# A change to a kernel

A Trainium2 kernel in raw Bass. Each change is traced through the code before it is run; then its result is given, and at the end why.

## The inputs

From the reference program:

~~~python
D_MODEL = 1024
BATCH = 1
SEQ = 512
DEPTH = 1
D_INNER = 2 * D_MODEL
D_ATTN = D_INNER // 2
D_SSM = D_INNER - D_ATTN
SB_HEAD_DIM = 64
SB_HEADS = D_ATTN // SB_HEAD_DIM
SSM_HEAD_DIM = 64
SSM_HEADS = D_SSM // SSM_HEAD_DIM
SSM_GROUPS = 2
SSM_STATE = 128
CONV_WIDTH = 4
SSD_CHUNK = 128
Q_BLOCK = 128
NORM_EPS = 1e-6
D_XBC = D_SSM + 2 * SSM_GROUPS * SSM_STATE
D_PROJ = 4 * D_ATTN + D_XBC + SSM_HEADS + D_SSM
DT_MIN = 1e-3
DT_MAX = 1e-1
DEPTH_2 = 2
N_MIXERS = 2
RWKV_HEAD = 64
RWKV_HEADS = D_MODEL // RWKV_HEAD
DECAY_LORA = 64
AAA_LORA = 64
MV_LORA = 32
GATE_LORA = 160
GN_EPS = 64e-5
N_RWKV_BRANCHES = 6
ATT_HEADS = 16
QK_HEAD = 64
V_HEAD = 64
Q_LORA = 256
KV_LORA = 128
IDX_HEADS = 8
IDX_DIM = 64
TOPK_MAX = 256
DSA_IN = Q_LORA + KV_LORA + IDX_DIM + IDX_HEADS
REL_BUCKETS = 32
REL_MAX_DIST = 128
D_FF = 2816
CONV_W = 3
DN_ALPHA = (2 * DEPTH_2) ** 0.25
DN_BETA = (8 * DEPTH_2) ** -0.25
LN_EPS = 1e-5
_drawn_inputs = setup_inputs
def setup_inputs(seed=0):
    out = dict(first_inputs(seed))
    for name, value in second_inputs(seed + 1).items():
        if name != "x":
            out[name + "_2"] = value
    return out
def setup_inputs(seed=0):
    import zlib
    import numpy as np
    out = dict(_drawn_inputs(seed))
    spreads = {}
    factors = {'conv_b': 6.389,
     'd_skip': 3.56,
     'rwkv_w1_2': 4.648,
     'rwkv_w2_2': 4.692,
     'rwkv_a0_2': 5.624,
     'rwkv_k_k_2': 8.0,
     'rwkv_k_a_2': 4.902,
     'rwkv_lnx_g_2': 8.0,
     'rwkv_lnx_b_2': 8.0,
     'dsa_q_norm_g_2': 8.0,
     'dsa_kv_norm_g_2': 8.0,
     'dsa_kidx_g_2': 8.0,
     'dsa_kidx_b_2': 8.0,
     'ffn_conv_b_2': 6.081}
    for name, (base, spread) in spreads.items():
        noise = np.random.default_rng([zlib.crc32(name.encode()), seed]).standard_normal(out[name].shape)
        drawn = base * np.exp(spread * noise) if base else spread * noise
        out[name] = jnp.asarray(drawn.astype(out[name].dtype))
    for name, factor in factors.items():
        out[name] = (out[name] * factor).astype(out[name].dtype)
    return out
~~~

## The kernel

This version passes the check below. Parts that the changes do not touch are left out, as marked.

~~~python
import numpy as np
import concourse.bass as bass
from concourse import mybir
from contextlib import ExitStack
P = 128
T = 512
D = 1024
KT = D // P
NB = T // P
HD = 64
H = D // HD
D_SSM = 1024
# ... lines 13 to 27 left out
SB_N = 1280
# ... lines 29 to 33 left out
COL_AT = {}
_n = 0
for _name, _w in COLS:
    COL_AT[_name] = _n
    _n += _w
N_COLS = _n
MATS = ["ident", "ones", "head_ones", "lt", "le", "gt", "neg_ge", "neg_ones", "flip", "neg_after", "lt_le64", "first64", "pairs64_0",
        "pairs64_1", "pairs64_2", "ident64"]
MAT_AT = {m: i for i, m in enumerate(MATS)}
# ... lines 43 to 55 left out
    return np.concatenate([np.asarray(out[m], np.float32) for m in MATS], axis=1)
# ... lines 57 to 75 left out
def program(nc, A, out, stop=None, dump=None):
# ... lines 77 to 85 left out
    def sem(name):
        section.append(nc.alloc_semaphore(name))
        return section[-1]
# ... lines 89 to 92 left out
    with ctx:
        F = [sb(f"act{i}", [P, KT, T]) for i in range(5)]
        ring = sb("weight_ring", [P, RING, CHUNK])
        cols = sb("cols", [P, N_COLS])
        squares = sb("squares", [P, len(MATS) * P])
        small = sb("small", [P, 256])
        mod = sb("mod", [P, 24])
        stat = sb("stat", [P, 2, T])
# ... lines 101 to 117 left out
        PS = ctx.enter_context(nc.psum_tensor("banks", [P, 8, T], f32))
        late = sb("late", [P, SB_N])
        aux = sb("aux", [P, 3584])
        ctx.callback(give_up, 0)
        restore("first")
        def col(name, i):
            return cols[:, COL_AT[name] + i:COL_AT[name] + i + 1]
        def mat(name):
            return squares[:, MAT_AT[name] * P:MAT_AT[name] * P + P]
        def mat4(name):
            return mat(name).unsqueeze(1).to_broadcast([P, 4, P])
        plan = []
        def planned(array, n_tiles, k_tiles, n_cols=P):
            for n in n_tiles:
# ... lines 132 to 141 stand in the diff
        planned(A["w_out"], range(16), 8)
        planned(A["w_rkv"], range(24), 8)
        planned(A["w_w1"], range(1), 8, 64)
        planned(A["w_a1"], range(1), 8, 64)
        planned(A["w_g1"], range(2), 8, 80)
        planned(A["w_o"], range(8), 8)
        planned(A["up0"], [i + j * FT for i in range(FT) for j in range(2)], 8)
        planned(A["down0"], range(FT), 8)
        planned(A["d_in"], range(4), 8)
        planned(A["d_widx"], range(1), 8, 8)
        planned(A["d_uq"], range(8), 2)
        planned(A["d_qidx"], range(4), 2)
        planned(A["d_wo"], range(8), 8)
# ... lines 155 to 157 left out
        weight_used = nc.alloc_semaphore("weight_used")
        stored = nc.alloc_semaphore("out_stored")
        at = {"issued": 0, "used": 0, "ahead": 0}
        def next_chunk(pe):
            i = at["used"]
            pe.wait_ge(weight_loaded[i % RING], 16 * (i // RING + 1))
            at["used"] += 1
            at["ahead"] = max(0, at["ahead"] - 1)
            return ring[:, i % RING, :]
# ... lines 167 to 169 left out
                def _(pe):
                    for p in programs:
                        p["tensor"](pe)
                @block.vector
                def _(dve):
                    for p in programs:
                        p["vector"](dve)
                @block.scalar
                def _(act):
                    for p in programs:
                        p["scalar"](act)
                @block.sync
                def _(sp):
                    stream(sp)
        def gemm_program(name, n_tiles, k_tiles, rhs, evac, n_cols=P, prepare=None, rhs_ready=None):
            per = -(-k_tiles // 8)
            first = at["used"] + at["ahead"]
            at["ahead"] += per * n_tiles
            names = list(evac)
            taken = {e: sem(name + "_taken_by_" + e) for e in names}
            who = lambda n: names[n % len(names)]
            nth = lambda n: n // len(names) + 1
            prepared = sem(name + "_prepared") if prepare else None
            def tensor(pe):
                for n in range(n_tiles):
                    if n >= 4:
                        pe.wait_ge(taken[who(n - 4)], nth(n - 4))
                    for k in range(k_tiles):
# ... lines 198 to 205 left out
                        if k % 8 == 7 or k == k_tiles - 1:
                            mm.then_inc(weight_used, 1)
            def run(e, eng):
                for n in range(n_tiles):
                    if who(n) == e:
                        eng.wait_ge(weight_used, first + per * (n + 1))
                        evac[e](eng, n, PS[0:n_cols, n % 4, :]).then_inc(taken[e], 1)
# ... lines 213 to 224 left out
        def split_program(name, k_tiles, rhs, evac, prepare=None, rhs_ready=None):
            x_high, x_low, w_high, w_low = open_split(name, 7, 2)
            first = at["used"] + at["ahead"]
            at["ahead"] += k_tiles
            (e, take), = evac.items()
            xh_made, xl_made, wh_made, wl_made, prepared, complete = (
                sem(f"{name}_{n}") for n in ("x_high", "x_low", "w_high", "w_low", "prepared", "complete"))
            def tensor(pe):
                for k in range(k_tiles):
# ... lines 234 to 244 left out
                    mm.then_inc(weight_used, 1)
            def take_all(eng):
                for n in range(8):
                    if n < 7:
                        eng.wait_ge(complete, n + 1)
                    else:
                        eng.wait_ge(weight_used, first + k_tiles)
                    take(eng, n, PS[:, n, :])
            def scalar(act):
                for k in range(k_tiles):
                    i = first + k
                    act.wait_ge(weight_loaded[i % RING], 16 * (i // RING + 1))
                    if k >= 2:
                        act.wait_ge(weight_used, i - 1)
                    nc.scalar.copy(w_high[:, k % 2, :], ring[:, i % RING, :]).then_inc(wh_made, 1)
# ... lines 260 to 263 left out
                    nc.scalar.copy(x_high[:, k % 2, :], rhs(k)).then_inc(xh_made, 1)
                if e == "act":
                    take_all(act)
            def vector(dve):
                if prepare:
                    prepare(0).then_inc(prepared, 1)
                for k in range(k_tiles):
# ... lines 271 to 273 left out
                    nc.vector.tensor_tensor(w_low[:, k % 2, :], ring[:, (first + k) % RING, :], w_high[:, k % 2, :].bitcast(f32), ALU.subtract).then_inc(wl_made, 1)
# ... lines 275 to 279 left out
        def split_chain(name, *jobs):
            x_high, x_low, w_high, w_low = open_split(name, 7, 2)
            first = at["used"] + at["ahead"]
# ... lines 283 to 285 left out
            xh_made, xl_made, wh_made, wl_made, prepared, complete, taken = (
                sem(f"{name}_{n}") for n in ("x_high", "x_low", "w_high", "w_low", "prepared", "complete", "taken"))
            n_prepared = [sum(1 for job, _ in steps[:s + 1] if job.get("prepare")) for s in range(len(steps))]
            def tensor(pe):
                for s, (job, k) in enumerate(steps):
# ... lines 291 to 310 left out
                    mm.then_inc(weight_used, 1)
            def take_all(eng, g):
                for n in range(8):
                    if n < 7:
                        eng.wait_ge(complete, 7 * g + n + 1)
                    else:
                        eng.wait_ge(weight_used, first + begins[g + 1])
                    jobs[g]["take"](eng, n, PS[:, n, :]).then_inc(taken, 1)
            def scalar(act):
                for s, (job, k) in enumerate(steps):
                    i = first + s
                    act.wait_ge(weight_loaded[i % RING], 16 * (i // RING + 1))
                    if s >= 2:
                        act.wait_ge(weight_used, i - 1)
                    nc.scalar.copy(w_high[:, s % 2, :], ring[:, i % RING, :]).then_inc(wh_made, 1)
# ... lines 326 to 329 left out
                    nc.scalar.copy(x_high[:, s % 2, :], job["rhs"](k)).then_inc(xh_made, 1)
# ... lines 331 to 335 left out
            def vector(dve):
# ... lines 337 to 343 left out
                for s, (job, k) in enumerate(steps):
                    prepare(s + 1)
                    dve.wait_ge(wh_made, s + 1)
                    nc.vector.tensor_tensor(w_low[:, s % 2, :], ring[:, (first + s) % RING, :], w_high[:, s % 2, :].bitcast(f32), ALU.subtract).then_inc(wl_made, 1)
# ... lines 348 to 358 left out
        def stream(sp):
            while at["issued"] < min(len(plan), at["used"] + RING):
                i = at["issued"]
                src, w = plan[i]
                if i >= RING:
                    sp.wait_ge(weight_used, i - RING + 1)
                sp.dma_start(ring[:, i % RING, 0:w], src).then_inc(weight_loaded[i % RING], 16)
                at["issued"] += 1
        def norm_program(name, x, n_tiles, n_channels, eps, gain, write, centered=False, bias=None, scratch=None, turn=0):
            summed, squared, eps_set, fixed = sem(name + "_summed"), sem(name + "_squared"), sem(name + "_eps_set"), sem(name + "_fixed")
            centred, rooted, scaled, shifted = sem(name + "_centred"), sem(name + "_rooted"), sem(name + "_scaled"), sem(name + "_shifted")
            sq = scratch
            means, squares_sum, root, eps_col = PS[:, 4 + 2 * turn, :], PS[:, 5 + 2 * turn, :], stat[:, turn, :], small[:, 250 + turn:251 + turn]
            sums = 1 if centered else 0
            def tensor(pe):
                if centered:
                    for i in range(n_tiles):
                        mm = nc.tensor.matmul(means, mat("ones"), x(i), start=i == 0, stop=i == n_tiles - 1)
                    mm.then_inc(summed, 1)
                for i in range(n_tiles):
                    pe.wait_ge(squared, i + 1)
                    mm = nc.tensor.matmul(squares_sum, mat("ones"), sq(i), start=i == 0, stop=i == n_tiles - 1)
                mm.then_inc(summed, 1)
            def scalar(act):
                for i in range(n_tiles):
                    if centered:
                        act.wait_ge(centred, i + 1)
                    nc.scalar.activation(sq(i), x(i), ACT.Square, scale=n_channels ** -0.5).then_inc(squared, 1)
                act.wait_ge(eps_set, 1)
                act.wait_ge(summed, sums + 1)
                nc.scalar.activation(root, squares_sum, ACT.Abs_reciprocal_sqrt, bias=eps_col).then_inc(rooted, 1)
                if bias is not None:
                    for i in range(n_tiles):
                        act.wait_ge(scaled, i + 1)
                        nc.scalar.activation(write(i), write(i), ACT.Identity, bias=bias(i)).then_inc(shifted, 1)
            def vector(dve):
                nc.vector.memset(eps_col, eps).then_inc(eps_set, 1)
                if centered:
                    dve.wait_ge(summed, 1)
                    for i in range(n_tiles):
                        nc.vector.scalar_tensor_tensor(out=x(i), in0=means, scalar=-1.0 / n_channels, in1=x(i),
                                                       op0=ALU.mult, op1=ALU.add).then_inc(centred, 1)
                dve.wait_ge(rooted, 1)
                fix = stat[:, 1 - turn, :]
                nc.vector.scalar_tensor_tensor(out=fix, in0=squares_sum, scalar=eps_col, in1=root, op0=ALU.add, op1=ALU.mult).then_inc(fixed, 1)
                dve.wait_ge(fixed, 1)
                nc.vector.scalar_tensor_tensor(out=fix, in0=fix, scalar=-0.5, in1=root, op0=ALU.mult, op1=ALU.mult).then_inc(fixed, 1)
                dve.wait_ge(fixed, 2)
                nc.vector.scalar_tensor_tensor(out=root, in0=fix, scalar=1.5, in1=root, op0=ALU.add, op1=ALU.mult).then_inc(fixed, 1)
                dve.wait_ge(fixed, 3)
                for i in range(n_tiles):
                    nc.vector.scalar_tensor_tensor(out=write(i), in0=x(i), scalar=gain(i), in1=root,
                                                   op0=ALU.mult, op1=ALU.mult).then_inc(scaled, 1)
            def written(pe, i):
                if bias is not None:
                    pe.wait_ge(shifted, i + 1)
                else:
                    pe.wait_ge(scaled, i + 1)
# ... lines 417 to 419 left out
        def loads(name, pairs):
            loaded = sem(name)
            with nc.Block() as block:
                @block.scalar
                def _(act):
                    for dst, src in pairs:
                        act.dma_start(dst, src).then_inc(loaded, 16)
                    act.wait_ge(loaded, 16 * len(pairs))
                @block.sync
                def _(sp):
                    stream(sp)
# ... lines 431 to 436 left out
        def checkpoint(name, ap=None):
            if stop == name:
                w = sem("dumped")
                with nc.Block() as block:
                    @block.sync
                    def _(sp):
                        sp.dma_start(dump, ap).then_inc(w, 16)
                        for i in range(RING):
                            sp.wait_ge(weight_loaded[i], 16 * len(range(i, at["issued"], RING)))
                        sp.wait_ge(w, 16)
                raise Stop
# ... lines 448 to 482 stand in the diff
                  dict(k_tiles=8, rhs=rows(h), ready=h_ready, by="act", take=lambda e, n, b: nc.scalar.mul(q[:, n, :], b, HD ** -0.5)),
                  dict(k_tiles=8, rhs=rows(h), by="act", take=copy_act(rows(k_))),
                  dict(k_tiles=8, rhs=rows(h), by="act", tokens=True, take=copy_act(lambda n: v_tok[:, n // 2, n % 2 * T:(n % 2 + 1) * T]))))
        restore("k")
        checkpoint("v", v[:, :, :])
        o = F[2]
# ... lines 489 to 491 left out
        third = lambda t, i: t[:, :, :].rearrange("p a b -> p (a b)")[:, i * SB_N:(i + 1) * SB_N]
        zs, soft, wts = [third(F[5], i) for i in range(3)], [third(F[6], i) for i in range(3)], [aux[:, 0:SB_N], aux[:, SB_N:2 * SB_N]]
        neg_ge_r, neg_ones_r, ident_r, late_r = (mats_r[:, i * P:(i + 1) * P] for i in range(4))
        zb = PS[:, 0:3, :].rearrange("p a b -> p (a b)")
        wb = PS[:, 3:6, :].rearrange("p a b -> p (a b)")
        z_ready, z_copied, size_ready, exped, logged = (sem("sb_" + n) for n in ("z_ready", "z_copied", "size", "exp_done", "log_done"))
# ... lines 498 to 503 stand in the diff
            @block.tensor
            def _(pe):
                def score(hh, dst, i):
                    nc.tensor.matmul(dst[:, SB_AT[i]:SB_AT[i] + SB_W[i]], head(k_, hh, i * P, (i + 1) * P),
                                     head(q, hh, i * P, T), start=i < 3, stop=False, skip_group_check=True)
                def hide_late(dst):
                    for i in range(NB):
                        mm = nc.tensor.matmul(dst[:, SB_AT[i]:SB_AT[i] + P], ident_r, late_r, start=False, stop=False, skip_group_check=True)
# ... lines 512 to 517 stand in the diff
                        for half in range(2):
                            mm = nc.tensor.matmul(PS[half * HD:(half + 1) * HD, 6 + p % 2, i * P:T],
                                                  v_tok[:, i, (2 * p + half) * HD:(2 * p + half + 1) * HD],
                                                  wts[half][:, SB_AT[i]:SB_AT[i] + SB_W[i]], start=i == 0, stop=i == NB - 1)
                    mm.then_inc(o_ready, 1)
                def sums(n):
                    pe.wait_ge(low_ready, n + 1)
                    for group in (range(1), range(1, NB)):
                        for part in (sp_high, sp_low):
                            for i in group:
                                for j in range(i, NB):
                                    mm = nc.tensor.matmul(wb[:, SB_AT[i] + (j - i) * P:SB_AT[i] + SB_W[i]], neg_ge_r if i == j else neg_ones_r,
                                                          part[:, n % 3, SB_AT[j]:SB_AT[j] + SB_W[j]], start=False, stop=False, skip_group_check=True)
# ... lines 531 to 538 left out
                for n in range(H):
                    if n + 3 < H:
                        pe.wait_ge(z_copied, n + 3)
                    for i in range(NB):
                        if n + 3 < H:
                            score(n + 3, zb, i)
                        if n and i < 2:
                            pe.wait_ge(w_exped, 2 * n - 1 + i)
                        score(n, wb, i)
# ... lines 548 to 553 stand in the diff
                products(H // 2 - 1)
            @block.vector
            def _(dve):
                def size(n):
                    dve.wait_ge(z_copied, n + 1)
                    if n >= 3:
                        dve.wait_ge(low_ready, n - 2)
                    nc.vector.scalar_tensor_tensor(out=soft[n % 3], in0=zs[n % 3], scalar=-1.0, in1=zs[n % 3], op0=ALU.mult, op1=ALU.min).then_inc(size_ready, 1)
                def softplus(n):
                    dve.wait_ge(logged, n + 1)
                    nc.vector.scalar_tensor_tensor(out=soft[n % 3], in0=zs[n % 3], scalar=0.0, in1=soft[n % 3], op0=ALU.max, op1=ALU.add).then_inc(soft_ready, 1)
                    dve.wait_ge(soft_ready, n + 1)
                    if n >= 3:
                        dve.wait_ge(w_ready, 2 * (n - 2))
# ... lines 568 to 573 stand in the diff
                nc.vector.tensor_copy(late_r, late[:, 0:P]).then_inc(mats_ready, 1)
                size(0)
                size(1)
                softplus(0)
                size(2)
                softplus(1)
                softplus(2)
                for n in range(H):
                    if n + 3 < H:
# ... lines 583 to 588 stand in the diff
            def _(act):
                def out_pair(p):
                    act.wait_ge(o_ready, p + 1)
                    nc.scalar.mul(o[:, p, :], PS[:, 6 + p % 2, :], EXP_UP).then_inc(o_taken, 1)
                def take_z(n):
                    act.wait_ge(z_ready, n + 1)
                    if n >= 3:
                        act.wait_ge(soft_ready, n - 2)
                    nc.scalar.copy(zs[n % 3], zb[:, 0:SB_N]).then_inc(z_copied, 1)
                def logs(n):
# ... lines 599 to 601 left out
                    nc.scalar.activation(soft[n % 3], soft[n % 3], ACT.Ln, bias=1.0, scale=EXP_UP).then_inc(logged, 1)
# ... lines 603 to 624 left out
            def _(sp):
                stream(sp)
        restore("after_sb")
        checkpoint("o", o[:, :, :])
        def conv_program(name, n_tiles, rhs, taps, w_col, b_col, dst, pair_out=None, split=None):
            first = at["used"] + at["ahead"]
            at["ahead"] += n_tiles
            step, silu_done = sem(name + "_step"), sem(name + "_silu")
            per_pair = 2 * taps + 1
            if split:
                x_high, x_low, w_high, w_low, x_src, x_ready = split
                xh_made, xl_made, wh_made, wl_made = (sem(f"{name}_{n}") for n in ("x_high", "x_low", "w_high", "w_low"))
            def high_of_weights(n):
                i = first + n
                nc.scalar.wait_ge(weight_loaded[i % RING], 16 * (i // RING + 1))
                if n >= 2:
                    nc.scalar.wait_ge(weight_used, i - 1)
                nc.scalar.copy(w_high[:, n % 2, :], ring[:, i % RING, :]).then_inc(wh_made, 1)
# ... lines 643 to 648 left out
            def tensor(pe):
                for n in range(n_tiles):
# ... lines 651 to 665 left out
                    mm.then_inc(weight_used, 1)
            def vector(dve):
# ... lines 668 to 673 left out
                for n in range(n_tiles):
                    dve.wait_ge(weight_used, first + n + 1)
                    if split and n + 2 < n_tiles:
                        low_of_weights(n + 2)
                    nc.vector.tensor_scalar(dst(n), PS[:, n % 4, :], w_col(n, taps - 1), b_col(n), ALU.mult, ALU.add).then_inc(step, 1)
                    for j in range(1, taps):
                        dve.wait_ge(step, steps(n) - taps + j)
                        nc.vector.scalar_tensor_tensor(out=dst(n)[:, j:], in0=PS[:, n % 4, 0:T - j], scalar=w_col(n, taps - 1 - j),
                                                       in1=dst(n)[:, j:], op0=ALU.mult, op1=ALU.add).then_inc(step, 1)
# ... lines 683 to 686 left out
            def scalar(act):
                if split:
                    for n in range(2):
                        high_of_weights(n)
                    for k in range(8):
                        if x_ready:
                            x_ready(act, k)
                        nc.scalar.copy(x_high[:, k, :], x_src(k)).then_inc(xh_made, 1)
                for n in range(n_tiles):
# ... lines 696 to 700 left out
                    nc.scalar.activation(dst(n), dst(n), ACT.Silu).then_inc(silu_done, 1)
# ... lines 702 to 707 left out
                def _(dve):
                    nc.vector.tensor_tensor(dst, a, b, ALU.mult)
                @block.sync
                def _(sp):
                    stream(sp)
# ... lines 713 to 728 left out
        dt_step, dt_act = sem("dt_step"), sem("dt_act")
        first = at["used"]
        with nc.Block() as block:
            @block.tensor
            def _(pe):
                w = next_chunk(pe)
                for b in range(NB):
                    for k in range(8):
                        mm = nc.tensor.matmul(PS[:, 0, b * H:(b + 1) * H], h[:, k, b * P:(b + 1) * P], w[:, k * H:(k + 1) * H], start=k == 0, stop=k == 7)
                mm.then_inc(weight_used, 1)
            @block.scalar
            def _(act):
                nc.scalar.activation(by_block(ea_), over_blocks("a_log"), ACT.Exp).then_inc(dt_act, 1)
                act.wait_ge(dt_step, 2)
                nc.scalar.activation(m_, m_, ACT.Exp).then_inc(dt_act, 1)
                act.wait_ge(dt_act, 2)
                nc.scalar.activation(m_, m_, ACT.Ln, bias=1.0).then_inc(dt_act, 1)
            @block.vector
            def _(dve):
                dve.wait_ge(weight_used, first + 1)
                nc.vector.tensor_tensor(by_block(z_), by_block(PS[:, 0, 0:64]), over_blocks("dt_bias"), ALU.add).then_inc(dt_step, 1)
                dve.wait_ge(dt_step, 1)
                nc.vector.tensor_scalar(m_, z_, 80.0, None, ALU.min).then_inc(dt_step, 1)
                dve.wait_ge(dt_act, 3)
                nc.vector.tensor_tensor(dt_, m_, z_, ALU.max).then_inc(dt_step, 1)
                dve.wait_ge(dt_step, 3)
                nc.vector.scalar_tensor_tensor(out=da_, in0=dt_, scalar=-1.0, in1=ea_, op0=ALU.mult, op1=ALU.mult).then_inc(dt_step, 1)
            @block.sync
            def _(sp):
                stream(sp)
# ... lines 759 to 766 left out
        zeroed = sem("state_zeroed")
        with nc.Block() as block:
            @block.vector
            def _(dve):
                nc.vector.memset(state, 0.0).then_inc(zeroed, 1)
# ... lines 772 to 780 left out
                    nc.tensor.matmul(PS[:, 0, 16:32], mat("ones"), da_c, start=True, stop=True).then_inc(cums, 1)
# ... lines 782 to 836 left out
                def _(act):
                    act.wait_ge(vec, 1)
                    nc.scalar.activation(etot, total, ACT.Exp).then_inc(sca, 1)
                    act.wait_ge(vec, 2)
                    nc.scalar.activation(cend, cend, ACT.Exp).then_inc(sca, 1)
                    act.wait_ge(vec, 4)
                    nc.scalar.copy(b_tok, PS[:, 3, 0:2 * P]).then_inc(sca, 1)
                    for q4 in range(4):
                        act.wait_ge(vec, 6 + 2 * q4)
                        nc.scalar.activation(c_exp[:, q4 * T:(q4 + 1) * T], PS[:, 4 + q4, :], ACT.Exp).then_inc(sca, 1)
                        act.wait_ge(vec, 7 + 2 * q4)
                        part = seg[:, q4 * T:(q4 + 1) * T]
                        nc.scalar.activation(part, part, ACT.Exp).then_inc(sca, 1)
# ... lines 850 to 867 left out
        norm_ssm, y_ssm_ready = norm_program("norm_ssm", rows(F[3]), 8, D, 1e-6, lambda i: col("ssm_norm_gain", i), rows(y_ssm),
                                             scratch=rows(F[6]))
# ... lines 870 to 883 left out
                def _(dve):
                    nc.vector.tensor_tensor(dst[:, :, 1:T], x[:, :, 0:T - 1], x[:, :, 1:T], ALU.subtract)
                    nc.vector.tensor_scalar(dst[:, :, 0:1], x[:, :, 0:1], -1.0, None, ALU.mult)
                @block.sync
                def _(sp):
                    stream(sp)
# ... lines 890 to 896 left out
                def _(pe):
                    for n in range(8):
                        if n >= 4:
                            pe.wait_ge(taken, n - 3)
                        for j, (w, hid) in enumerate(parts):
                            mm = nc.tensor.matmul(PS[:, n % 4, :], w[:, n * P:(n + 1) * P], hid, start=j == 0, stop=j == len(parts) - 1)
                        mm.then_inc(ready, 1)
# ... lines 904 to 909 left out
                    def _(act):
                        run(act)
                else:
                    @block.vector
                    def _(dve):
                        run(dve)
# ... lines 916 to 955 left out
            def _(act):
                for i in range(8):
                    act.wait_ge(e1, i + 1)
                    nc.scalar.activation(tmp[:, i, :], kk[:, i, :], ACT.Square).then_inc(e2, 1)
                act.wait_ge(e3, 1)
                nc.scalar.activation(sums16, PS[0:H, 0, :], ACT.Sqrt).then_inc(e2, 1)
# ... lines 962 to 1011 left out
            def _(act):
                act.wait_ge(s1, 13)
                nc.scalar.activation(ALL(sig), ALL(sig), ACT.Exp, scale=-C0).then_inc(s2, 1)
                act.wait_ge(s1, 15)
                nc.scalar.activation(ALL(sig), ALL(tmp), ACT.Exp, scale=C0).then_inc(s2, 1)
                act.wait_ge(s2, 2)
                nc.scalar.activation(ALL(tmp), ALL(tmp), ACT.Exp, scale=-C0).then_inc(s2, 1)
                nc.scalar.activation(e_mid, mid, ACT.Exp, scale=-C0).then_inc(s2, 1)
# ... lines 1020 to 1034 left out
            def _(dve):
                nc.vector.memset(S_, 0.0).then_inc(s_zero, 1)
# ... lines 1037 to 1047 left out
        with nc.Block() as block:
# ... lines 1049 to 1173 left out
            def _(dve):
                def take_gram(i, n, x):
# ... lines 1176 to 1184 left out
                    bank, dst = (2 * x, with_b[c % 4]) if n in (1, 3) else (2 * x, with_k[c % 4])
# ... lines 1186 to 1234 left out
            def _(pool):
                for c in range(NCH):
                    i, x = c // 2, c % 2
                    nt = with_b[c % 4].rearrange("p (h w) -> p h w", h=8)[:, :, 0:LC]
                    pool.wait_ge(gram_moved, 6 * i + 2 * x + 1)
                    nc.gpsimd.tensor_tensor(by_pair(G_[x]), by_pair(G_[x]), over_pairs(ident64), ALU.add).then_inc(start_made, 1)
                    pool.wait_ge(gram_moved, 6 * i + 2 * x + 2)
                    nc.gpsimd.tensor_tensor(by_pair(GT_[c % 4]), nt, over_pairs(first_mask_t), ALU.mult).then_inc(start_made, 1)
                    pool.wait_ge(start_made, 3 * c + 2)
                    nc.gpsimd.tensor_tensor(by_pair(GT_[c % 4]), by_pair(GT_[c % 4]), over_pairs(ident64), ALU.add).then_inc(start_made, 1)
# ... lines 1245 to 1261 left out
        yy, sq = r, tmp
# ... lines 1263 to 1266 left out
            def _(pe):
                for i in range(8):
                    mm = nc.tensor.matmul(PS[:, i, :], mat("head_ones"), yy[:, i, :], start=True, stop=True).then_inc(n3, 1)
                for i in range(8):
                    pe.wait_ge(n2, i + 1)
                    mm = nc.tensor.matmul(PS[0:H, 0, :], of_heads[:, i * H:(i + 1) * H], sq[:, i, :], start=i == 0, stop=i == 7)
                mm.then_inc(n3, 1)
                pe.wait_ge(n1, 10)
                for i in range(8):
                    nc.tensor.matmul(PS[:, i, :], to_heads[:, i * P:(i + 1) * P], sums16, start=True, stop=True).then_inc(n3, 1)
# ... lines 1277 to 1293 left out
            def _(act):
                for i in range(8):
                    act.wait_ge(n1, i + 1)
                    nc.scalar.activation(sq[:, i, :], yy[:, i, :], ACT.Square, scale=HD ** -0.5).then_inc(n2, 1)
                act.wait_ge(n1, 9)
                act.wait_ge(n3, 9)
                nc.scalar.activation(sums16, PS[0:H, 0, :], ACT.Sqrt, bias=small[0:H, 250:251]).then_inc(n2, 1)
# ... lines 1301 to 1310 left out
        def layer_norm(layer, which):
            i0 = (2 * layer + which) * 8
            return norm_program(f"ln{layer}{which}", rows(x), 8, D, 1e-5, lambda i: col("ln_g", i0 + i), rows(x), centered=True,
                 bias=lambda i: col("ln_b", i0 + i), scratch=rows(F[3]))
# ... lines 1315 to 1333 left out
        first = at["used"]
        with nc.Block() as block:
            @block.tensor
            def _(pe):
                w = next_chunk(pe)
                for b in range(NB):
                    for k in range(8):
                        mm = nc.tensor.matmul(PS[:, 0, b * 8:(b + 1) * 8], x[:, k, b * P:(b + 1) * P], w[:, k * 8:(k + 1) * 8], start=k == 0, stop=k == 7)
                mm.then_inc(weight_used, 1)
            @block.vector
            def _(dve):
                dve.wait_ge(weight_used, first + 1)
                nc.vector.tensor_scalar(w_idx, PS[:, 0, 0:32], 8 ** -0.5 * 64 ** -0.5, None, ALU.mult).then_inc(w_idx_taken, 1)
            @block.sync
            def _(sp):
                stream(sp)
        norm("norm_cq", c_q, 2, 256, 1e-6, lambda i: col("q_norm_g", i), c_q, scratch=rows(F[8]))
        norm("norm_ckv", lambda i: c_kv, 1, P, 1e-6, lambda i: col("kv_norm_g", 0), lambda i: c_kv, scratch=rows(F[8]))
        norm("norm_kidx", lambda i: k_idx, 1, P, 1e-5, lambda i: col("kidx_g", 0), lambda i: k_idx, centered=True,
             bias=lambda i: col("kidx_b", 0), scratch=rows(F[8]))
# ... lines 1354 to 1369 left out
            def _(pe):
                nc.tensor.matmul(PS[0:16, 0, :], rb, oneh[:, 0:T], start=True, stop=True)
                nc.tensor.matmul(PS[0:16, 1, 0:P], rb, oneh[:, T:BAND], start=True, stop=True).then_inc(band_made, 1)
                for b in range(NB):
                    mm = nc.tensor.transpose(PS[:, 2, b * P:(b + 1) * P], low[:, 2, b * P:(b + 1) * P], mat("ident"))
                mm.then_inc(tok_made, 1)
            @block.scalar
            def _(act):
                act.wait_ge(band_made, 1)
                nc.scalar.copy(band, PS[0:16, 0:2, :].rearrange("p a b -> p (a b)")[:, 0:BAND]).then_inc(band_taken, 1)
                act.wait_ge(tok_made, 1)
                nc.scalar.copy(ckv_tok, PS[:, 2, :]).then_inc(tok_taken, 1)
            @block.sync
            def _(sp):
                sp.wait_ge(band_taken, 1)
                sp.dma_start(band_dram.ap(), band).then_inc(band_stored, 16)
                sp.wait_ge(band_stored, 16)
                for i in range(2):
                    src = bass.AP(band_dram, i * 8 * BAND, [[1, P], [BAND, 8], [1, T]])
                    sp.dma_start(toep[i][:, :, :], src).then_inc(toep_loaded, 16)
                stream(sp)
# ... lines 1391 to 1394 left out
        with nc.Block() as block:
            @block.tensor
            def _(pe):
                for b in range(1, NB):
                    n = (b + 1) * P
                    for i in range(8):
                        half_p = slice(i % 2 * HD, (i % 2 + 1) * HD)
                        if b > 1:
                            pe.wait_ge(sc_relu, 8 * (b - 2) + i + 1)
                        nc.tensor.matmul(PS[:, i, 0:n], qi[half_p, i // 2, b * P:(b + 1) * P], low[half_p, 3, 0:n], start=True, stop=True).then_inc(sc_made, 1)
            @block.scalar
            def _(act):
                for b in range(1, NB):
                    n = (b + 1) * P
                    for i in range(8):
                        act.wait_ge(sc_made, 8 * (b - 1) + i + 1)
                        if b > 1:
                            act.wait_ge(sc_added, 9 * (b - 2) + i + 1)
                        nc.scalar.activation(rel[i][:, 0:n], PS[:, i, 0:n], ACT.Relu).then_inc(sc_relu, 1)
            @block.vector
            def _(dve):
# ... lines 1416 to 1442 left out
                nc.vector.tensor_copy(mask[:, 0, 0:P], mat("neg_after")).then_inc(select, 1)
            @block.sync
            def _(sp):
                sp.wait_ge(toep_loaded, 32)
        LG_BANK = [(2, 0), (3, 0), (2, P), (4, 0)]
# ... lines 1448 to 1455 left out
        (qa_made, qa_moved, lg_made, lg_masked, negated, exped, inverted, scaled, pt_made, pt_moved, ol_made, ol_moved,
         oo_made, oo_moved) = (sem("dsa_" + n) for n in names)
        with nc.Block() as block:
            @block.tensor
            def _(pe):
# ... lines 1461 to 1467 left out
                def logits(hh):
# ... lines 1469 to 1471 left out
                    for b in range(NB):
                        n = (b + 1) * P
                        bank, at0 = LG_BANK[b]
# ... lines 1475 to 1478 left out
                def turn(hh):
                    pe.wait_ge(scaled, 4 * hh + 4)
# ... lines 1481 to 1515 left out
            def _(dve):
                for hh in range(H):
# ... lines 1518 to 1521 left out
                    for b in range(NB):
                        n = (b + 1) * P
                        bank, at0 = LG_BANK[b]
                        nc.vector.tensor_tensor_reduce(out=lg[p][:, L_AT[b]:L_AT[b] + n], in0=PS[:, bank, at0:at0 + n], in1=mask[:, b, 0:n],
                                                       scale=1.0, scalar=-3e38, op0=ALU.add, op1=ALU.max,
# ... lines 1527 to 1532 left out
                    for b in range(NB):
                        part = lg[p][:, L_AT[b]:L_AT[b] + (b + 1) * P]
                        nc.vector.tensor_scalar(part, part, rs[:, 4 * p + b:4 * p + b + 1], None, ALU.mult).then_inc(scaled, 1)
            @block.scalar
            def _(act):
                def absorbed(hh):
# ... lines 1539 to 1541 left out
                    nc.scalar.copy(qabs[hh % 2], PS[:, 0, :]).then_inc(qa_moved, 1)
# ... lines 1543 to 1552 left out
                for hh in range(H + 1):
                    if hh + 2 < H:
                        absorbed(hh + 2)
                    if hh < H:
# ... lines 1557 to 1559 left out
                        nc.scalar.copy(pt_, PS[:, 5:8, :].rearrange("p a b -> p (a b)")[:, 0:SB_N]).then_inc(pt_moved, 1)
                    if hh:
                        act.wait_ge(oo_made, hh)
                        half_p = slice((hh - 1) % 2 * HD, ((hh - 1) % 2 + 1) * HD)
                        nc.scalar.copy(att[half_p, (hh - 1) // 2, :], PS[half_p, 0, :]).then_inc(oo_moved, 1)
                    if hh + 1 < H:
                        exps(hh + 1)
                    if hh < H:
                        act.wait_ge(ol_made, hh + 1)
                        nc.scalar.copy(olat, PS[:, 1, :]).then_inc(ol_moved, 1)
# ... lines 1570 to 1573 left out
        with nc.Block() as block:
            @block.sync
            def _(sp):
                sp.dma_start(out, ALL(x)).then_inc(stored, 16)
                sp.wait_ge(stored, 16)
def weight_tiles(w, n_cols=P):
    k, n = w.shape
    return np.ascontiguousarray(w.reshape(k // P, P, n // n_cols, n_cols).transpose(2, 1, 0, 3).reshape(n // n_cols, P, -1))
def weight_rows(w):
    return np.ascontiguousarray(w).reshape(-1, P, D)
def columns(v):
    return np.ascontiguousarray(v).reshape(-1, P).T
def lay_out(i):
    row = lambda v: np.broadcast_to(v.reshape(1, -1), (P, v.size))
    c = {"c": columns(i["c"]), "b_ada": columns(i["b_ada"]), "norm_in_gain": columns(i["norm_in_gain"]),
# ... lines 1589 to 1595 left out
         "kv_norm_g": columns(i["dsa_kv_norm_g_2"]), "kidx_g": columns(np.tile(i["dsa_kidx_g_2"][0], 2)),
         "kidx_b": columns(np.tile(i["dsa_kidx_b_2"][0], 2)),
         "ffn_conv_w": columns(i["ffn_conv_w_2"]), "ffn_conv_b": columns(i["ffn_conv_b_2"])}
    w_in = i["w_in"][0]
    d_in = i["dsa_w_in_2"][0]
    at = D_XBC0 = 4096 + 1536
# ... lines 1602 to 1608 stand in the diff
         "w_rkv": weight_rows(i["rwkv_w_rkv_2"][0]),
         "w_w1": weight_tiles(i["rwkv_w1_2"][0], 64), "w_a1": weight_tiles(i["rwkv_a1_2"][0], 64),
         "w_g1": weight_tiles(i["rwkv_g1_2"][0], 80), "w_w2": i["rwkv_w2_2"][0], "w_a2": i["rwkv_a2_2"][0],
         "w_g2": i["rwkv_g2_2"][0], "w_o": weight_rows(i["rwkv_w_o_2"][0]),
         "d_in": weight_tiles(np.concatenate([d_in[:, :384], d_in[:, 384:448], d_in[:, 384:448]], axis=1)),
         "d_widx": weight_tiles(d_in[:, 448:456], 8),
         "d_uq": weight_tiles(i["dsa_w_uq_2"][0]), "d_uk": i["dsa_w_uk_2"][0].reshape(H // 2, P, P).transpose(1, 0, 2).reshape(P, -1),
         "d_uv": i["dsa_w_uv_2"][0].transpose(1, 0, 2).reshape(P, -1), "d_qidx": weight_tiles(i["dsa_w_qidx_2"][0]),
         "d_wo": weight_rows(i["dsa_w_o_2"][0]), "rel_bias": i["rel_bias_2"]}
    a["of_heads"], a["to_heads"] = head_selectors()
    for l in range(2):
        a[f"up{l}"] = weight_tiles(i["ffn_w_up_2"][l])
# ... lines 1621 to 1633 left out
~~~

## The check

Each version is built for the chip and then run in the instruction-level simulator with its race detector on. The run must end, and the outputs must be finite and agree with the reference within bounds. A version can fail by a data race, a semaphore race, a deadlock, NaN or inf, wrong values, a read of memory that it has not written, or a refusal by the build. The simulator fills memory that was never written with NaN and refuses most reads of bytes that still belong to an earlier tile.

## Change 1, to the kernel above

~~~diff
--- before.py
+++ after.py
@@ -132,10 +132,11 @@
                 for k in range(0, k_tiles, 8):
                     w = min(8, k_tiles - k)
                     plan.append((array[n, :, k * n_cols:(k + w) * n_cols], w * n_cols))
-        planned(A["w_ada"], range(24), 8)
+        planned(A["w_ada"], range(16), 8)
         planned(A["w_q"], range(8), 8)
         planned(A["w_k"], range(8), 8)
         planned(A["w_v"], range(8), 8)
+        planned(A["w_ada"], range(16, 24), 8)
         planned(A["w_in"], range(20), 8)
         planned(A["w_dt"], range(1), 8, 16)
         planned(A["w_z"], range(8), 8)
@@ -448,35 +449,92 @@
         def rows(t):
             return lambda i: t[:, i, :]
         x, h = F[0], F[1]
-        loads("inputs_loaded", [(cols[:, :], A["cols"]), (squares[:, :], A["squares"]), (x[:, :, :], A["xT"]),
-                                (late[:, :], A["late"])])
-        c_ready, mod_taken = sem("c_ready"), sem("mod_taken")
-        first = at["used"]
-        with nc.Block() as block:
-            @block.scalar
-            def _(act):
-                nc.scalar.activation(small[:, 0:8], cols[:, COL_AT["c"]:COL_AT["c"] + 8], ACT.Silu).then_inc(c_ready, 1)
-            @block.tensor
-            def _(pe):
-                pe.wait_ge(c_ready, 1)
-                for n in range(24):
-                    w = next_chunk(pe)
-                    for k in range(8):
-                        mm = nc.tensor.matmul(PS[:, 0, n:n + 1], w[:, k * P:(k + 1) * P], small[:, k:k + 1], start=k == 0, stop=k == 7)
-                    mm.then_inc(weight_used, 1)
-            @block.vector
-            def _(dve):
-                dve.wait_ge(weight_used, first + 24)
-                nc.vector.tensor_tensor(mod[:, :], PS[:, 0, 0:24], cols[:, COL_AT["b_ada"]:COL_AT["b_ada"] + 24], ALU.add).then_inc(mod_taken, 1)
-                dve.wait_ge(mod_taken, 1)
-                nc.vector.scalar_tensor_tensor(out=small[:, 8:16], in0=mod[:, 8:16], scalar=1.0,
-                                               in1=cols[:, COL_AT["norm_in_gain"]:COL_AT["norm_in_gain"] + 8],
-                                               op0=ALU.add, op1=ALU.mult).then_inc(mod_taken, 1)
-            @block.sync
-            def _(sp):
-                stream(sp)
-        norm_in, h_ready = norm_program("norm_in", rows(x), 8, D, 1e-6, lambda i: small[:, 8 + i:9 + i], rows(h),
-                                        bias=lambda i: mod[:, i:i + 1], scratch=rows(F[3]))
+        n_early = (MAT_AT["ones"] + 1) * P
+        c_ready, zeroed, mod_taken = sem("c_ready"), sem("rows_zeroed"), sem("mod_taken")
+        rows_made, rows_taken, cols_made = sem("ada_rows_made"), sem("ada_rows_taken"), sem("ada_cols_made")
+        cols_in, mats_in, rest_in, x_in = sem("cols_in"), sem("mats_in"), sem("rest_in"), [sem(f"x_in{i}") for i in range(4)]
+        squared, summed, rooted, fixed, eps_set = (sem("norm_in_" + n) for n in ("squared", "summed", "rooted", "fixed", "eps_set"))
+        scaled, shifted = sem("norm_in_scaled"), sem("norm_in_shifted")
+        root, fix, eps_col, sq = stat[:, 0, :], stat[:, 1, :], small[:, 250:251], F[3]
+        def ada_rows(pe, bank):
+            for k in range(8):
+                w, g = next_chunk(pe), k % 4 * 32
+                for half in range(2):
+                    mm = nc.tensor.matmul(PS[g:g + 1, bank + half, :], small[:, k:k + 1], w[:, half * T:(half + 1) * T],
+                                          start=k < 4, stop=k >= 4, skip_group_check=True)
+                mm.then_inc(weight_used, 1)
+            return mm
+        def ada_cols(row_of, bank, at_col):
+            for n in range(8):
+                mm = nc.tensor.matmul(PS[:, bank, at_col + n:at_col + n + 1], row_of(n), mat("ones")[:, 0:1], start=True, stop=True, skip_group_check=True)
+            return mm
+        def first_tensor(pe):
+            pe.wait_ge(c_ready, 1)
+            pe.wait_ge(zeroed, 4)
+            ada_rows(pe, 0)
+            pe.wait_ge(mats_in, 16)
+            for i in range(KT):
+                pe.wait_ge(squared, i + 1)
+                mm = nc.tensor.matmul(PS[:, 5, :], mat("ones"), sq[:, i, :], start=i == 0, stop=i == KT - 1)
+            mm.then_inc(summed, 1)
+            pe.wait_ge(rows_taken, 2)
+            ada_cols(lambda n: aux[:, n * P:(n + 1) * P], 4, 0).then_inc(cols_made, 1)
+            ada_rows(pe, 2)
+            pe.wait_ge(rows_taken, 4)
+            ada_cols(lambda n: aux[:, D + n * P:D + (n + 1) * P], 6, 0).then_inc(cols_made, 1)
+        def first_scalar(act):
+            act.dma_start(cols[:, :], A["cols"]).then_inc(cols_in, 16)
+            act.dma_start(squares[:, 0:n_early], A["squares"][:, 0:n_early]).then_inc(mats_in, 16)
+            for i in range(0, KT, 2):
+                act.dma_start(x[:, i:i + 2, :], A["xT"][:, i:i + 2, :]).then_inc(x_in[i // 2], 16)
+            act.dma_start(squares[:, n_early:], A["squares"][:, n_early:]).then_inc(rest_in, 16)
+            act.dma_start(late[:, :], A["late"]).then_inc(rest_in, 16)
+            act.wait_ge(cols_in, 16)
+            nc.scalar.activation(small[:, 0:8], cols[:, COL_AT["c"]:COL_AT["c"] + 8], ACT.Silu).then_inc(c_ready, 1)
+            for i in range(KT):
+                act.wait_ge(x_in[i // 2], 16)
+                nc.scalar.activation(sq[:, i, :], x[:, i, :], ACT.Square, scale=D ** -0.5).then_inc(squared, 1)
+            act.wait_ge(weight_used, 8)
+            for half in range(2):
+                nc.scalar.copy(aux[:, half * T:(half + 1) * T], PS[:, half, :]).then_inc(rows_taken, 1)
+            act.wait_ge(eps_set, 1)
+            act.wait_ge(summed, 1)
+            nc.scalar.activation(root, PS[:, 5, :], ACT.Abs_reciprocal_sqrt, bias=eps_col).then_inc(rooted, 1)
+            act.wait_ge(weight_used, 16)
+            for half in range(2):
+                nc.scalar.copy(aux[:, D + half * T:D + (half + 1) * T], PS[:, 2 + half, :]).then_inc(rows_taken, 1)
+            act.wait_ge(mod_taken, 3)
+            for i in range(KT):
+                act.wait_ge(scaled, i + 1)
+                nc.scalar.activation(h[:, i, :], h[:, i, :], ACT.Identity, bias=mod[:, i:i + 1]).then_inc(shifted, 1)
+            act.wait_ge(rest_in, 32)
+        def first_vector(dve):
+            for bank in range(4):
+                nc.vector.memset(PS[:, bank, :], 0.0).then_inc(zeroed, 1)
+            nc.vector.memset(eps_col, 1e-6).then_inc(eps_set, 1)
+            b_ada = cols[:, COL_AT["b_ada"]:COL_AT["b_ada"] + 24]
+            dve.wait_ge(cols_in, 16)
+            dve.wait_ge(cols_made, 1)
+            nc.vector.tensor_tensor(mod[:, 8:16], PS[:, 4, 0:8], b_ada[:, 8:16], ALU.add).then_inc(mod_taken, 1)
+            dve.wait_ge(mod_taken, 1)
+            nc.vector.scalar_tensor_tensor(out=small[:, 8:16], in0=mod[:, 8:16], scalar=1.0,
+                                           in1=cols[:, COL_AT["norm_in_gain"]:COL_AT["norm_in_gain"] + 8],
+                                           op0=ALU.add, op1=ALU.mult).then_inc(mod_taken, 1)
+            dve.wait_ge(rooted, 1)
+            nc.vector.scalar_tensor_tensor(out=fix, in0=PS[:, 5, :], scalar=eps_col, in1=root, op0=ALU.add, op1=ALU.mult).then_inc(fixed, 1)
+            dve.wait_ge(fixed, 1)
+            nc.vector.scalar_tensor_tensor(out=fix, in0=fix, scalar=-0.5, in1=root, op0=ALU.mult, op1=ALU.mult).then_inc(fixed, 1)
+            dve.wait_ge(fixed, 2)
+            nc.vector.scalar_tensor_tensor(out=root, in0=fix, scalar=1.5, in1=root, op0=ALU.add, op1=ALU.mult).then_inc(fixed, 1)
+            dve.wait_ge(fixed, 3)
+            dve.wait_ge(mod_taken, 2)
+            for i in range(KT):
+                nc.vector.scalar_tensor_tensor(out=h[:, i, :], in0=x[:, i, :], scalar=small[:, 8 + i:9 + i], in1=root,
+                                               op0=ALU.mult, op1=ALU.mult).then_inc(scaled, 1)
+            dve.wait_ge(cols_made, 2)
+            nc.vector.tensor_tensor(mod[:, 0:8], PS[:, 6, 0:8], b_ada[:, 0:8], ALU.add).then_inc(mod_taken, 1)
+        norm_in = {"tensor": first_tensor, "vector": first_vector, "scalar": first_scalar}
+        h_ready = lambda eng, i: eng.wait_ge(shifted, i + 1)
         q, k_, v = F[2], F[3], F[4]
         v_tok = v[:, :, :].rearrange("p a b -> p (a b)").rearrange("p (b c) -> p b c", b=NB)
         run_stage(norm_in, split_chain("qkv",
@@ -498,6 +556,8 @@
         soft_ready, high_ready, low_ready = sem("sb_soft_ready"), sem("sb_high_ready"), sem("sb_low_ready")
         w_ready, w_exped, wts_ready = sem("w_ready"), sem("w_exped"), sem("wts_ready")
         o_ready, o_taken, mats_ready = sem("o_ready"), sem("o_taken"), sem("sb_mats_ready")
+        gate_zeroed, gate_taken, gate_cols, gate_done = sem("gate_zeroed"), sem("gate_rows_taken"), sem("gate_cols_made"), sem("gate_done")
+        gate_first = at["used"]
         with nc.Block() as block:
             def head(t, hh, a, b):
                 return t[hh % 2 * HD:(hh % 2 + 1) * HD, hh // 2, a:b]
@@ -512,6 +572,8 @@
                     return mm
                 def products(p):
                     pe.wait_ge(wts_ready, 2 * p + 2)
+                    if p == 0:
+                        pe.wait_ge(gate_done, 1)
                     if p >= 2:
                         pe.wait_ge(o_taken, p - 1)
                     for i in range(NB):
@@ -548,6 +610,12 @@
                     if n + 3 < H:
                         hide_late(zb).then_inc(z_ready, 1)
                     hide_late(wb)
+                    if n == 0:
+                        pe.wait_ge(gate_zeroed, 2)
+                        ada_rows(pe, 6)
+                    if n == 1:
+                        pe.wait_ge(gate_taken, 2)
+                        ada_cols(lambda i: stat[:, i // 4, i % 4 * P:(i % 4 + 1) * P], 6, 0).then_inc(gate_cols, 1)
                     if n >= 2 and n % 2 == 0:
                         products(n // 2 - 1)
                     sums(n)
@@ -568,6 +636,8 @@
                     nc.vector.tensor_copy(sp_high[:, n % 3, :], soft[n % 3]).then_inc(high_ready, 1)
                     dve.wait_ge(high_ready, n + 1)
                     nc.vector.tensor_tensor(sp_low[:, n % 3, :], soft[n % 3], sp_high[:, n % 3, :].bitcast(f32), ALU.subtract).then_inc(low_ready, 1)
+                for half in range(2):
+                    nc.vector.memset(PS[:, 6 + half, :], 0.0).then_inc(gate_zeroed, 1)
                 nc.vector.tensor_copy(neg_ge_r, mat("neg_ge")).then_inc(mats_ready, 1)
                 nc.vector.tensor_copy(neg_ones_r, mat("neg_ones")).then_inc(mats_ready, 1)
                 nc.vector.tensor_copy(ident_r, mat("ident")).then_inc(mats_ready, 1)
@@ -583,6 +653,13 @@
                         size(n + 3)
                     dve.wait_ge(w_exped, 2 * n + 2)
                     nc.vector.tensor_scalar(wts[n % 2], wts[n % 2], 1.0, None, ALU.min).then_inc(wts_ready, 1)
+                    if n == 0:
+                        dve.wait_ge(weight_used, gate_first + 8)
+                        for half in range(2):
+                            nc.vector.tensor_copy(stat[:, half, :], PS[:, 6 + half, :]).then_inc(gate_taken, 1)
+                    if n == 1:
+                        dve.wait_ge(gate_cols, 1)
+                        nc.vector.tensor_tensor(mod[:, 16:24], PS[:, 6, 0:8], cols[:, COL_AT["b_ada"] + 16:COL_AT["b_ada"] + 24], ALU.add).then_inc(gate_done, 1)
                     if n + 3 < H:
                         softplus(n + 3)
             @block.scalar
@@ -1602,7 +1679,7 @@
     a = {"xT": np.ascontiguousarray(i["x"][0].T.reshape(KT, P, T).transpose(1, 0, 2)),
          "cols": np.ascontiguousarray(np.concatenate([c[n] for n, _ in COLS], axis=1)),
          "squares": square_constants(), "late": late_constant(), "bucket1h": bucket_constant(),
-         "w_ada": weight_tiles(i["w_ada"][0]),
+         "w_ada": np.concatenate([weight_rows(i["w_ada"][0][:, n * D:(n + 1) * D]) for n in (1, 0, 2)]),
          "w_q": weight_rows(w_in[:, :D]), "w_k": weight_rows(w_in[:, D:2 * D]),
          "w_v": weight_rows(w_in[:, 2 * D:3 * D]), "w_in": weight_tiles(w_in[:, 3 * D:at]), "w_z": weight_rows(w_in[:, at + 16:]),
          "w_dt": weight_tiles(w_in[:, at:at + 16], 16), "w_out": weight_rows(i["w_out"][0]),
~~~

### Trace

1. Hunks in order.
- Plan: `w_ada` splits into 16 chunks before `w_q`, and 8 chunks after `w_v`.
- Opening: the `loads` call, the 24-column block and `norm_program` go. `first_tensor`, `first_scalar` and `first_vector` replace them, using banks 0-6, `aux`, `stat`, `small`, `mod`, `F[3]` and new semaphores, and run in one stage with `split_chain("qkv", ...)`.
- Stick-breaking block: gate semaphores and `gate_first`; `products(0)` waits on `gate_done`; PE computes gate rows into banks 6 and 7 and columns into bank 6; DVE zeroes those banks, copies them to `stat` and writes `mod[:, 16:24]`.
- `lay_out`: `w_ada` becomes rows in the order 1, 0, 2.

2. Layout. `weight_rows` of a `[1024, 1024]` slice gives `[8, 128, 1024]`; three of them give 24 chunks. `planned` takes `array[n, :, 0:1024]`, so chunk k is contraction rows kP to kP+127. The order is scale, shift, gate, matching `mod[:, 8:16]`, `mod[:, 0:8]`, `mod[:, 16:24]`. Agrees.

3. `ada_rows(pe, 0)`. k=0 writes partition 0 of banks 0 and 1 with `start=True`; k=3 writes partition 96; k=4 returns to partition 0 with `start=False`; k=7 ends at 96. Does one start clear another group's bits? The Trainium skill's PSUM page says the clear covers the bank by the quadrants written, and each k below 4 has its own quadrant, so no. The 124 other rows are zeroed by DVE, and `pe.wait_ge(zeroed, 4)` covers all four banks. `ada_cols` contracts 128 rows with a ones column, which adds the four partial rows. The arithmetic is right.

4. Opening waits. The order is: ACT squares, then `act.wait_ge(weight_used, 8)`, met by PE's first eight chunks, which need `c_ready`, `zeroed` and their own weight loads. PE then waits `mats_in` and `squared`, both earlier on ACT. `rows_taken` 2 follows `weight_used` 8. DVE's `cols_made` 1 follows, then `mod_taken` 1 and 2. `rooted` follows `summed`. `rows_taken` 4 follows `weight_used` 16, `cols_made` 2 follows that, and `mod_taken` 3 comes after DVE's eight `scaled`. ACT waits `mod_taken` 3 before the bias. No cycle appears.
   The split x DMAs each have their own semaphore, and ACT's waits on them reach DVE through `squared`, `summed` and `rooted`. `mod[:, 0:8]` is written before ACT reads it. Bank 5 is read by ACT and then by DVE after `rooted`, so no collision.

5. Chunk counting. Previously the ada block had traced its 24 `next_chunk` calls before `split_chain` was called, so `first` there was 24. What does `first` become now? `run_stage(norm_in, split_chain("qkv", ...))` evaluates its arguments first. `first_tensor` has merely been defined; its `next_chunk` calls happen when the tensor block runs `p["tensor"](pe)`. The line is `first = at["used"] + at["ahead"]`.
   At that point `at` is `{"issued": 0, "used": 0, "ahead": 0}`: nothing earlier takes a chunk, and nothing in the hunk adds 16 to `at["ahead"]`. So `first` is 0, while PE takes chunks 0 to 15 for ada and the first `w_q` chunk is number 16.

6. Does something restore the offset? `gemm_program`, `split_program` and `conv_program` each reserve with `at["ahead"] += ...`; the new dictionary `norm_in` has only three functions and reserves nothing. Lines 283 to 285 and the head of `run_stage` are left out; they are unchanged code, and `first` as printed is what `scalar`, `vector` and `take_all` use. The offset stays 0.

7. Consequence on ACT. After `first_scalar`, the chain runs `i = first + s`, `act.wait_ge(weight_loaded[i % RING], 16 * (i // RING + 1))`.
- Trip s=0: i=0, so it waits `weight_loaded[0] >= 16`, already met by ada chunk 0. The right wait is for chunk 16, at slot `16 % RING`.
- `nc.scalar.copy(w_high[:, 0, :], ring[:, 0, :])` then reads slot 0. If RING divides 16 the slot happens to be the right one, but the wait is for an older load; otherwise the slot is also wrong.
- In either case slot 0 is reloaded by `sp.dma_start(ring[:, i % RING, 0:w], src)` with chunk RING, and later ones, after PE's `weight_used` only. Nothing orders ACT's read against that DMA: SP waits `weight_used`, which PE's ada matmuls have already raised.
- Middle, s=12: `weight_used >= 11`, already met by the 16 ada increments.
- Last, s=23: i=23, waiting `weight_used >= 22`, which is chain step 5 finished instead of step 21.

8. Second effect: `if s >= 2: act.wait_ge(weight_used, i - 1)` guards `w_high[:, s % 2, :]`. At s=2 it asks for 1, and 16 is already there, so the copy may overwrite `w_high[:, 0, :]` while PE is still to read step 0. DVE's read `ring[:, (first + s) % RING, :]` hangs on `wh_made` alone and has the same weak ordering. The left-out waits at 326 to 329 could narrow the `w_high` overlap, but do not order the chunk DMA that the printed load wait should have covered.

9. `take_all`: `eng.wait_ge(weight_used, first + begins[g + 1])` for n=7 asks for 8 in job 0, already met, so bank 7 may be read while PE still accumulates into it. That is another unordered PSUM access.

10. Gate hunk. `gate_first = at["used"]` is taken after the stage is traced; 16 plus the chain's 24 give 40 if the left-out tensor lines take one chunk per step. DVE waits `gate_first + 8`. PE at n=1 waits `gate_taken` 2, which DVE raises at n=0 after `w_exped` 2, which PE's `sums(0)` feeds first. `products(0)` at n=2 waits `gate_done`, raised by DVE at n=1. No cycle; bank 6 is reused in order.

11. Weighing. The arithmetic, layout and gate close. The unreserved 16 chunks leave ACT reading ring slots and bank 7, and overwriting `w_high`, under waits that were met long before. With the race detector on, the ring read against the weight DMA or bank 7 is expected to be reported before any value is compared; wrong values come second.

Verdict before the run: it fails with a data race (chance of passing: 4 in 100).

### Result

The version failed with a data race.

~~~text
RaceCondition: Single-core race (core 0)
READ(weight_ring) without proper synchronization with prior op WRITE(weight_ring) that updates weight_loaded0 to 64, but this READ only waited on weight_loaded0 >= 48. The prior op is SDMA packets on HWDGE queue of SP (qSPDynamicHW) engines 0,1,2,3,4,5,6,7,8,9,10,11,12,13,14,15 (#18 on engine 0).
Prior Instruction I-1165 :  SP DMACopy wait:S[weight_used]>=13 out=[dt.float32@weight_ring_set:[[6144, 128], [1, 1024]]] in=[dt.float32@in_w_q_set+262144:[[1024, 128], [1, 1024]]] queue=qSPDynamicHW mode=Copy oob_is_err=True cce_op=AluOpType.bypass single_packet=False ant_dge_precooked=True  update:S[weight_loaded0]+=16
Current Instruction I-983 : ACT TensorCopy wait:S[weight_loaded0]>=16 out=[dt.float32r@qkv_w_high_set:[[2048, 128], [1, 1024]]] in=[dt.float32@weight_ring_set:[[6144, 128], [1, 1024]]]  update:S[qkv_w_high]++1
~~~

## Trying a fix

Step 5 of the trace found this fault: `first` is 0 instead of 16. ACT's I-983 therefore waits `weight_loaded0` >= 16, while SP's I-1165 reloads slot 0 with a `w_q` chunk after `weight_used` >= 13. The repair must reserve 16 chunks before `split_chain` is called.

~~~diff
--- before.py
+++ after.py
@@ -535,4 +535,5 @@
             nc.vector.tensor_tensor(mod[:, 0:8], PS[:, 6, 0:8], b_ada[:, 0:8], ALU.add).then_inc(mod_taken, 1)
         norm_in = {"tensor": first_tensor, "vector": first_vector, "scalar": first_scalar}
+        at["ahead"] += 16
         h_ready = lambda eng, i: eng.wait_ge(shifted, i + 1)
         q, k_, v = F[2], F[3], F[4]
~~~

With the reservation, `first` becomes 16, so ACT's load waits, DVE's ring reads and the last bank's wait name the chain's own chunks. The 16 calls of `next_chunk` in `first_tensor` use the reservation up again, and `gate_first` should be 40. The remaining risk is a second fault that the first hid: the left-out users of `stat` or `aux`, or the accumulation in four quadrants. The printed waits of both blocks close, so passing is likely. Chance of passing: 84 in 100.

The patched version passed the check.

The run confirms that 16 reserved chunks remove the race and that no second fault stops the version in the check; it was not run on a chip. It does not test the gate hunk alone. The patch cures the fault by correcting the base index, and gives up no overlap and no part of the change. The same line could stand at any other place in the hunk before the call of `split_chain`, as long as it is outside the bodies of the functions, which run only later.

## Why change 1 failed

The rule comes from the code: chunks taken by work that is traced later must be reserved before a later program computes `first`. In the first kernel the ada block was traced before the chain was built, so `first` was 24 and needed no reservation. A chip would be harmed: by the code, slot 0 holds another chunk's weights, so step 0 splits the wrong data (not run).

The trace in hindsight. The forecast was right, and step 5 decided it.

Step 7 is too wide where it says that nothing orders ACT's read against the reload of slot 0 "with chunk RING, and later ones". Chunks 6 and 12 were loaded before PE used them, and ACT had waited `weight_used` for 16; the unordered load in the message is chunk 18. Its open alternative is settled: a ring row of 6144 and chunks of 1024 make RING 6, and 16 % 6 is 4, so the slot is wrong too.

Steps 6, 8 and 9 rest partly on left-out lines. The `w_high` and bank 7 faults of steps 8 and 9 are not in the message, and the check reports neither in the patched version. The pass supports step 10's gate count of 40.

To carry over. When a block that was traced at once becomes part of a fused stage, check that the chunks it will take are reserved before the next program computes its base index. Then recompute that program's first ring slot and load wait from the new base.
